# A change to a kernel

A Trainium2 kernel in Tile. Each change is traced through the code before it is run; then its result is given, and at the end why.

## The inputs

From the reference program:

~~~python
D_MODEL = 1024
BATCH = 1
SEQ = 512
DEPTH = 2
DEC_BATCH = 8
DEC_SEQ = 8
PAST_LEN = 256
PAGE_SIZE = 128
BRANCH_WIDTH = D_MODEL // 2
N_BRANCH = 3
S5_WIDTH = BRANCH_WIDTH
S5_GROUP = 16
S5_GROUPS = S5_WIDTH // S5_GROUP
S5_STATE = 64
FOX_HEAD_DIM = 64
FOX_HEADS = BRANCH_WIDTH // FOX_HEAD_DIM
FOX_WIDTH = FOX_HEADS * FOX_HEAD_DIM
Q_BLOCK = 128
SSD_WIDTH = BRANCH_WIDTH
SSD_HEAD_DIM = 64
SSD_HEADS = SSD_WIDTH // SSD_HEAD_DIM
SSD_GROUPS = 2
SSD_STATE = 128
SSD_CONV = 4
SSD_CHUNK = 128
SSD_CONV_DIM = SSD_WIDTH + 2 * SSD_GROUPS * SSD_STATE
D_IN = N_BRANCH * D_MODEL + S5_WIDTH + 3 * FOX_WIDTH + FOX_HEADS + SSD_WIDTH + SSD_CONV_DIM + SSD_HEADS
D_FF = ((8 * D_MODEL // 3 + 127) // 128) * 128
N_EXPERTS = 8
TOP_K = 2
D_FF_EXPERT = D_MODEL
N_DENSE = (DEPTH + 1) // 2
N_MOE = DEPTH // 2
ALPHA = (2 * DEPTH) ** 0.25
BETA = (8 * DEPTH) ** -0.25
LN_EPS = 1e-5
RMS_EPS = 1e-5
kernel_name = 'hybrid_s5_fox_ssd_decoder_step'
~~~

## The kernel

This version passes the check below. Parts that the changes do not touch are left out, as marked.

~~~python
import math
from contextlib import ExitStack, nullcontext
import concourse.bass as bass
import concourse.tile as tile
from concourse import mybir
from concourse._compat import with_exitstack
F32 = mybir.dt.float32
F32R = mybir.dt.float32r
I32 = mybir.dt.int32
U32 = mybir.dt.uint32
AF = mybir.ActivationFunctionType
OP = mybir.AluOpType
AX = mybir.AxisListType
ET = mybir.EngineType
PSUM = bass.MemoryType.PSUM
DRAM = bass.MemoryType.DRAM
P = 128
D = 1024
NP_ = 512
NB, NS = 8, 8
T = NP_ + NB * NS
HF = T // 2
KT = D // P
# ... lines 24 to 26 left out
C_GATE, C_U, C_Q, C_K, C_V, C_FG, C_Z, C_XBC, C_DT = 0, 3072, 3584, 4096, 4608, 5120, 5128, 5640, 6664
DFF = 2816
NE, FE = 8, 1024
CAP = 176
# ... lines 31 to 43 stand in the diff
    act, dve, pool, pe, sp = nc.scalar, nc.vector, nc.gpsimd, nc.tensor, nc.sync
    consts = ctx.enter_context(tc.tile_pool(name="consts", bufs=1))
    wk = ctx.enter_context(tc.tile_pool(name="wk", bufs=2))
    ps = ctx.enter_context(tc.tile_pool(name="ps", bufs=1, space=PSUM))
    dr = ctx.enter_context(tc.tile_pool(name="dr", bufs=1, space=DRAM))
    xx = ctx.enter_context(ExitStack())
# ... lines 50 to 56 stand in the diff
        return U("A", shape, dt, name)
    def SW(name="s"):
        return U("S", [P, 512], F32, name)
    def phase(name, **bufs):
        st_ = ExitStack()
        cur["pool"] = st_.enter_context(tc.tile_pool(name=name, bufs=1, reuse_waits="tile"))
        cur["bufs"] = bufs
        return st_
    def W5(name="w"):
        return U("W", [P, 512], F32, name)
    def V5(name="v"):
        return wk.tile([P, 512], F32, name=name, tag="v5", bufs=4)
    def MM(n=HF, name="mm"):
        return ps.tile([P, 512], F32, name=name, tag="mm", bufs=2)
    def PX(name="px"):
        return ps.tile([P, 512], F32, name=name, tag="px", bufs=2)
    def PA(name="pa"):
        return ps.tile([P, 512], F32, name=name, tag="pa", bufs=1)
    def PF(name="pf"):
        return ps.tile([P, 512], F32, name=name, tag="pf", bufs=2)
    def P5(name="p5"):
        return ps.tile([P, 512], F32, name=name, tag="p5", bufs=1)
    def cp(out, in_):
        return act.activation(out, in_, AF.Copy)
    def mul(e, out, a, b):
        return e.tensor_tensor(out, a, b, op=OP.mult)
# ... lines 83 to 86 left out
    def stt(out, a, s, b, op0, op1):
        dve.scalar_tensor_tensor(out, a, s, b, op0=op0, op1=op1)
# ... lines 89 to 96 left out
    def bc(ap, axis, n):
        u = ap.unsqueeze(axis)
        shp = list(u.shape)
        shp[axis] = n
        return u.to_broadcast(shp)
    def dexp(out, x, n):
        ki_ = wk.tile([P, 80], I32, name="eki", bufs=1)
        f = wk.tile([P, 3, 80], F32, name="ef", bufs=1)
# ... lines 105 to 133 left out
    pidx = consts.tile([P, 1], I32, name="pidx")
    pool.iota(pidx, pattern=[[0, 1]], base=0, channel_multiplier=1)
    pb_i = consts.tile([P, 1], I32, name="pb_i")
    dve.tensor_scalar(pb_i, pidx, 3, None, op0=OP.arith_shift_right)
# ... lines 138 to 182 left out
    dve.tensor_scalar(me_i, pidx, 4, 1, op0=OP.arith_shift_right, op1=OP.bitwise_and)
# ... lines 184 to 193 left out
    sp.dma_start(out=pgt, in_=pt_flat.unsqueeze(0).to_broadcast([P, 16]))
    pgi = []
# ... lines 196 to 198 left out
        dve.tensor_tensor(t, t, pidx.to_broadcast([P, 16]), op=OP.add)
# ... lines 200 to 209 left out
        sp.dma_start(out=xt[:n], in_=src)
    def x_tr(i):
        n = P if i < 4 else 64
        xt = xts[i]
        for k0 in (0, 4):
            pt = (PX, PF)[k0 // 4]("xp")
            pv = pt.rearrange("p (k t) -> p k t", k=4)
            for k in range(4):
                tr(pv[:, k, :n], xt[:n, (k0 + k) * P:(k0 + k + 1) * P], n)
            s = slice(i * P, i * P + n)
            split(xh[:, k0:k0 + 4, s], xl[:, k0:k0 + 4, s], pv[:, :, :n])
# ... lines 221 to 223 left out
    def wload(src, c0, ncol, kt, after=None):
# ... lines 225 to 231 left out
        if after is not None:
            tc.add_manual_dep(i_.ins, after.ins.name, mybir.DependencyInfo(
                mybir.DependencyClass.Sync, mybir.DependencyReason.DATA), reason="gather first")
        return raw
    def wsplit(raw, ncol, kt, e=None):
        w = []
        for a in range(0, kt, 4):
            n = min(4, kt - a)
# ... lines 240 to 245 left out
            if e is None:
# ... lines 247 to 250 left out
            w.append((hi, lo))
        return w
    def mm3(outs, w, kt, x, sls, st=True, sp_=True, m=P):
        for o, s in zip(outs, sls):
            for k in range(kt):
                wh_, wl_ = w[k // 4]
# ... lines 257 to 263 stand in the diff
        for hs in (((0,), (1,)) if by_half else ((0, 1),)):
            for j in range(ncol // P):
                w = wsplit(first.pop(0) if first else wload(src, c0 + j * P, P, kt), P, kt)
                o = [MM()[:, :HF] for h in hs]
                mm3(o, w, kt, x, [HS[h] for h in hs])
# ... lines 269 to 271 left out
    KZ = [dr.tile([4, P, 256], F32, name=f"KZ{l}") for l in range(2)]
    KD = [dr.tile([4, P, 2, 512], F32, name=f"KD{l}") for l in range(2)]
    QD = [dr.tile([4, P, 2, 512], F32, name=f"QD{l}") for l in range(2)]
    VD = [dr.tile([4, P, 512], F32, name=f"VD{l}") for l in range(2)]
    XD = [dr.tile([8, P, T], F32, name=f"XD{l}") for l in range(2)]
    FD = [dr.tile([4, P, T], F32, name=f"FD{l}") for l in range(2)]
    YS = [dr.tile([4, P, T], F32, name=f"YS{l}") for l in range(2)]
    MD = [dr.tile([8, P, T], F32, name=f"MD{l}") for l in range(2)]
    GD = [dr.tile([24, P, T], F32, name=f"GD{l}") for l in range(2)]
    ZD = [dr.tile([4, P, T], F32, name=f"ZD{l}") for l in range(2)]
    CD = [dr.tile([P, 2, 16, 144], F32, name=f"CD{l}") for l in range(2)]
    BD = [dr.tile([P, 16, 2, P], F32, name=f"BD{l}") for l in range(2)]
    UD = [dr.tile([512, 576], F32, name=f"UD{l}") for l in range(2)]
    YD = [dr.tile([512, 576], F32, name=f"YD{l}") for l in range(2)]
    CTD = [dr.tile([8, 512], F32, name=f"CTD{l}") for l in range(2)]
    a8 = [consts.tile([P, 2, 8, 16], F32, name=f"a8{l}") for l in range(2)]
    def cmul(e, orr, oi, ar, ai, br_, bi, t):
        mul(e, orr, ar, br_)
        mul(e, t, ai, bi)
        sub(e, orr, orr, t)
# ... lines 292 to 298 stand in the diff
        for i, nm in enumerate(("s5_lam_re", "s5_lam_im")):
            sp.dma_start(out=lam[:, i, :].rearrange("p (a n) -> p a n", a=2),
                         in_=A[nm][l].rearrange("(a g) n -> g a n", a=2))
        ldt = wk.tile([P, 16], F32, name="ldt", bufs=1)
        for a in range(2):
            sp.dma_start(out=ldt[a * 64:(a + 1) * 64],
                         in_=A["s5_log_dt"][l, a * 16:(a + 1) * 16].unsqueeze(0).to_broadcast([64, 16]))
        dq = wk.tile([P, 4], F32, name="dq", bufs=1)
        dl = lamt[:4, 256:384]
# ... lines 308 to 320 stand in the diff
        bb = s5b[:, 0:512].rearrange("p (i g c) -> p i g c", i=2, g=16)
        cc = s5b[:, 512:1024].rearrange("p (i g c) -> p i g c", i=2, g=16)
        lr, li, dt, th, mag, kf, r, rc, wv, sn, cs, ar, ai, nr, den, qr, qi, t1 = [sm[:, i] for i in range(18)]
# ... lines 324 to 330 left out
        ki = wk.tile([P, 16], I32, name="ki", bufs=1)
# ... lines 332 to 337 left out
        stt(r, kf, -c1, th, OP.mult, OP.add)
        stt(r, kf, -c2, r, OP.mult, OP.add)
        stt(r, kf, -c3, r, OP.mult, OP.add)
        lim = 3.1415925
        for src, off, dst in ((r, 0.0, sn), (r, math.pi / 2, cs)):
# ... lines 343 to 367 left out
        def powers(t, i1):
            tmp = wk.tile([P, 4, 16], F32, name="ptmp", bufs=1)
            for s, n in ((1, 1), (2, 2), (4, 4)):
                o = i1 + s
                m = lambda q: bc(t[:, q, i1 + s - 1, :], 1, n)
                v = lambda q: t[:, q, i1:i1 + n, :]
                cmul(e, t[:, 0, o:o + n, :], t[:, 1, o:o + n, :], m(0), m(1), v(0), v(1), tmp[:, :n])
# ... lines 375 to 390 stand in the diff
        cp(s5b[:, 512:1024], pt)
        bbd = []
        for i in range(2):
            t_ = V5("bbd").rearrange("p (g a c) -> p g a c", g=16, a=2)
            pool.memset(t_, 0.0)
# ... lines 396 to 408 stand in the diff
            mul(en, o0, cr, pr_)
            mul(en, t_, ci, pi_)
            sub(en, o0, o0, t_)
            mul(en, o1, cr, pi_)
            mul(en, t_, ci, pr_)
            stt(o1, o1, -1.0, t_, OP.mult, OP.subtract)
# ... lines 415 to 427 stand in the diff
                    pe.matmul(pt[g * 32:(g + 1) * 32, 0:P], lhsT=bbd[i][:, q * 4 + g].rearrange("p a c -> p (a c)"),
                              rhs=ca[:, i, g, 0:8].rearrange("p t c -> p (t c)"), start=(i == 0), stop=(i == 1))
            kz = wk.tile([P, HF], F32, name="kz", tag="v288", bufs=4)
            pool.memset(kz[:, 0:P], 0.0)
# ... lines 432 to 437 stand in the diff
            for s in range(8):
                act.dma_start(out=uc[a][s * 16:(s + 1) * 16],
                              in_=UD[l].rearrange("(g c) (s k) -> s c g k", c=16, s=8)[7 - s, :, a * 16:(a + 1) * 16])
        V = [UA([P, 16, 73], name=f"V{i}") for i in range(2)]
        s5s = V5("s5s")
        s5f = V5("s5f")
        vs = [s5s[:, i * P:(i + 1) * P].rearrange("p (g b) -> p g b", g=16) for i in range(2)]
        h0 = [s5s[:, (2 + i) * P:(3 + i) * P] for i in range(2)]
        for i, nm in enumerate(("state_s5_re", "state_s5_im")):
            sh = wk.tile([P, HF], F32, name="sh", tag="v288", bufs=4)[:, 0:P]
            for a in range(2):
                act.dma_start(out=sh[:, a * 64:(a + 1) * 64],
                              in_=A[nm][l].rearrange("b (a g) n -> a b g n", a=2)[a])
# ... lines 451 to 455 left out
        for q in range(4):
            bm = UA([P, 4, 2, P], name="bmu")
            act.dma_start(out=bm, in_=BD[l][:, q * 4:q * 4 + 4])
            for i in range(2):
                pt = P5()
                pv = pt[:, :288].rearrange("p (g k) -> p g k", g=4)
# ... lines 462 to 495 left out
        for b in range(1, 8):
            C = [bc(V[i][:, :, 8 + b * 8], 2, 7) for i in range(2)]
# ... lines 498 to 531 left out
        for q in range(4):
# ... lines 533 to 540 left out
            for a in range(2):
                tu = tus[:, a:8:2]
                pt = P5()
                pv = pt[:, :288].rearrange("p (g k) -> p g k", g=4)
# ... lines 545 to 548 left out
                yv = yg[a][:, q * 4:q * 4 + 4, :]
# ... lines 550 to 598 left out
    def load_params(l):
        params_dma(l)
        params_tr(l)
    def params_dma(l):
        prow[l] = rows = V5("prow")[:104, 0:P]
        for nm, r0, n in (("b_gate", R_BG, 24), ("ln1_g", R_L1G, 8), ("ln1_b", R_L1B, 8), ("ln2_g", R_L2G, 8),
                          ("ln2_b", R_L2B, 8), ("ssd_conv_w", R_CW, 32), ("ssd_conv_b", R_CB, 8),
                          ("s5_b_glu", R_GLU, 4), ("ssd_norm_w", R_NW, 4)):
            s = A[nm][l]
            if len(s.shape) == 2:
                s = s.rearrange("a b -> (a b)")
            sp.dma_start(out=rows[r0:r0 + n], in_=s.rearrange("(r c) -> r c", c=P))
        for i, nm in enumerate(("b_fgate", "ssd_dt_bias", "ssd_a_log", "ssd_d")):
            sp.dma_start(out=tokp[l][:, i * 8:(i + 1) * 8], in_=A[nm][l].unsqueeze(0).to_broadcast([P, 8]))
    def params_tr(l):
        rows = prow[l]
        pt = PX()
        tr(pt[:, :104], rows, 104)
        cp(prm[l], pt[:, :104])
        dve.tensor_scalar(prm[l][:, R_BG:R_BG + 24], prm[l][:, R_BG:R_BG + 24], 0.5, None, op0=OP.mult)
        dve.tensor_scalar(prm[l][:, R_CW:R_CB + 8], prm[l][:, R_CW:R_CB + 8], 0.5, None, op0=OP.mult)
        dve.tensor_scalar(prm[l][:, R_NW:R_NW + 4], prm[l][:, R_NW:R_NW + 4], 0.5, None, op0=OP.mult)
# ... lines 621 to 627 stand in the diff
            if h == 0:
                us[j] = wk.tile([P, 8, 72], F32, name="us", tag="xp", bufs=4)
            ov = o.rearrange("p (k s) -> p s k", s=8)
            for a, b, k0 in (((0, 36, 8),), ((0, 28, 44), (28, 36, 0)))[h]:
                cp(us[j][:, :, k0:k0 + b - a], ov[:, :, a:b])
            if h == 1:
                i_ = pool.dma_start(out=UD[l][j * P:(j + 1) * P].rearrange("p (s k) -> p s k", s=8), in_=us[j])
                if j == 0:
                    S["late"] = i_
            for at, f in hooks:
                if (j, h) == at:
                    f()
        colblocks(A["w_in"][l], C_U, 512, 8, X, ev_u, by_half=True, first=first)
    def mixer(l):
        w_in = A["w_in"][l]
        raw = wload_fd(w_in)
        w = wsplit(raw, 16, 8)
        fd = wk.tile([16, T], F32, name="fd", tag="xp", bufs=4)
        o = [MM()[:16, :HF] for h in range(2)]
        mm3(o, w, 8, X, HS, m=16)
        for h in range(2):
            cp(fd[:, HS[h]], o[h])
        pt = PX()
        pv = pt[:, :80].rearrange("p (i c) -> p i c", c=16)
# ... lines 652 to 675 left out
        stt(ss[:, 2], ss[:, 2], 2.0, ss[:, 0], OP.mult, OP.mult)
        lf1 = lf.rearrange("p i a h -> p (i a h)")
        stt(lf1, lf1, 0.0, ss[:, 2], OP.max, OP.add)
# ... lines 679 to 681 left out
        S["lf"] = lf
        cs8 = wk.tile([P, 8, 24], F32, name="cs8", bufs=1)
        pt = PX()
        for j0 in (0, 4):
            cst = W5("cst")
            act.dma_start(out=cst[:24], in_=A["state_conv"][l].rearrange("b j c -> (b j) c")[:, j0 * P:j0 * P + 512])
            for j in range(4):
                tr(pt[:, (j0 + j) * 24:(j0 + j + 1) * 24], cst[:24, j * P:(j + 1) * P], 24)
        cp(cs8.rearrange("p a b -> p (a b)"), pt[:, :192])
# ... lines 691 to 700 stand in the diff
        fillers(l)
        y5 = s5_glu(l, *sg)
        yv = hilo(y5)
        fill_z(l, 4 - NZ[l], NZ[l])
        merge5(l, yv)
    def dense(src, c0, kt, x, hs=(0, 1)):
        w = wsplit(wload(src, c0, P, kt), P, kt)
        o = [MM()[:, :HF] for h in hs]
        mm3(o, w, kt, x, [HS[h] for h in hs])
        return o
    def kqv_fox(l, w_in):
        kS, qS = S["kS"], S["qS"] = [wk.tile([P, 4, 64], F32, name=n, bufs=1) for n in ("kS", "qS")]
        vn = S["vn"] = wk.tile([P, 512], F32, name="vn", bufs=1)
        pool.memset(vn[64:], 0.0)
        vS = wk.tile([P, HF], F32, name="vS", tag="h288", bufs=4)[:, 0:256].rearrange("p (j t) -> p j t", j=4)
        def tok(v, out, D_):
# ... lines 717 to 719 left out
            d = wk.tile([P, T], F32, name="tok", tag="xp", bufs=4)[:, 0:512]
# ... lines 721 to 724 left out
        def kqv(j):
            cs = slice(j * P, (j + 1) * P)
            ov = lambda oi: O[oi][l, 0].rearrange("(i p) h d -> p i (h d)", p=P)[:, :, cs]
            ts = []
# ... lines 729 to 754 left out
        pt = PF()
# ... lines 756 to 759 left out
        pt = PF()
# ... lines 761 to 814 left out
        for hp in range(4):
            if hp < 3:
                kqv(hp + 1)
            else:
                for t, d, oi in ((kS, wk.tile([P, T], F32, name="ks", tag="xp", bufs=4)[:64, 0:512], 9), (vS, vn[:64], 10)):
# ... lines 820 to 824 left out
            for h2 in range(2):
                for i in range(4):
                    pend.append(((hp, i, h2), front(hp, i, h2)))
                    if len(pend) > FLAG:
                        u_, r_ = pend.pop(0)
                        back(*u_, r_)
        for u_, r_ in pend:
            back(*u_, r_)
    def lag(units, front, back, n):
        pend = []
        for u in units:
            pend.append((u, front(*u)))
            if len(pend) > n:
                u_, r_ = pend.pop(0)
# ... lines 839 to 854 stand in the diff
                if l == 0:
                    pool.tensor_copy(lmv[64:, :, k, e], bc(ident[64:, 64:128].rearrange("p (s e q) -> p s e q", s=4, e=2)[:, :, e], 2, 2))
                pool.tensor_tensor(lmv[:64, :, k, e], l4[:, 2 * k:2 * k + 2].unsqueeze(1).unsqueeze(3).to_broadcast([64, 4, 2, 8]),
                                   bc(mq.rearrange("p (s e q) -> p s e q", s=4, e=2)[:, :, e], 2, 2), op=OP.mult)
        yt = U("ST", [P, 512], name="yfs")[:, 0:256].rearrange("p (k b q) -> p k b q", k=4, b=8)
        def front(bp):
# ... lines 861 to 865 left out
            for e in range(2):
                c0 = bp * 16 + e * 8
                dve.tensor_tensor(qbv[:, e, :, e], bc(qS[:, :, c0:c0 + 8], 2, 2),
                                  hm2.unsqueeze(1).unsqueeze(3).to_broadcast([P, 4, 2, 8]), op=OP.mult)
                for g in range(2):
                    dve.tensor_copy(lx[:, g, :, e],
                                    bc(lfp[:, bp * 4 + 2 * e + g].rearrange("p (k h) -> p k h", k=4), 3, 8))
            vpg = {}
            sc = PA()[:, :320]
# ... lines 875 to 956 left out
                xpt[j] = wk.tile([P, 603], F32, name="xp", tag="xp", bufs=4)
# ... lines 958 to 989 left out
    def ssd(l):
# ... lines 991 to 995 left out
        pt = PX()
# ... lines 997 to 1000 left out
        pt = PX()
# ... lines 1002 to 1014 left out
        def front(i):
            n = P if i < 4 else 64
            ts = slice(i * P, i * P + n)
# ... lines 1018 to 1056 left out
        def back(i, r_):
            XC, xdd, bt, yt = r_
            n = P if i < 4 else 64
            ts = slice(i * P, i * P + n)
# ... lines 1061 to 1133 left out
    def ssd_sample(l, adt, XC, xdd, bt, yo, h0s):
        adx = SW("adx")
        pool.tensor_copy(adx[:64].rearrange("p (h d) -> p h d", h=8), bc(adt[:64, 4, :], 2, 64))
        pt = PX()
# ... lines 1138 to 1142 left out
        for g in range(2):
# ... lines 1144 to 1154 left out
            for q in range(2):
# ... lines 1156 to 1167 left out
                for bh in range(2):
# ... lines 1169 to 1171 left out
                    mul(dve, hv, hv, bc(eto[:, hp, bh * 4:bh * 4 + 4], 2, P))
                    add(dve, hv, hv, pt.rearrange("p (b n) -> p b n", b=4))
                act.dma_start(out=hdst[hp], in_=t_)
    def wload_fd(w_in):
        raw = wt_([P, 8, P], F32, "wr")
# ... lines 1177 to 1188 stand in the diff
    def fill_z(l, j0, n):
        def ev_z(j, h, o):
            j += j0
            t_ = wk.tile([P, HF], F32, name="zt_", tag="h288", bufs=4)
            act.activation(t_, o, AF.Tanh, scale=0.5)
            stt(t_, t_, 1.0, o, OP.add, OP.mult)
            act.dma_start(out=ZD[l][j, :, HS[h]], in_=t_)
        if n:
# ... lines 1197 to 1239 stand in the diff
        for j in range(4):
            t = wk.tile([P, T], F32, name="yft", tag="xp", bufs=4)
            pool.dma_start(out=t, in_=FD[l][j])
            split(yh[j // 2][:, j % 2], yl[j // 2][:, j % 2], t)
        return YV(yh, yl)
    def hilo(y):
        yh = [UA([P, 2, T], F32R, name=f"yh{i}") for i in range(2)]
        yl = [UA([P, 2, T], F32R, name=f"yl{i}") for i in range(2)]
# ... lines 1248 to 1251 left out
    def xsum(h, j):
        t = U("XS", [P, HF], F32, name="xsum")
        add(dve if h else pool, t, xh[:, j, HS[h]].bitcast(F32), xl[:, j, HS[h]].bitcast(F32))
        return t
    def psum_(e, tiles, t):
        e.tensor_tensor(t, tiles[0], tiles[1], op=OP.add)
        for x in tiles[2:]:
            e.tensor_tensor(t, t, x, op=OP.add)
    class Norm:
# ... lines 1261 to 1267 left out
        def ready(self, j):
            R = self.R
# ... lines 1270 to 1277 left out
        def finish(self, pr, g0, b0, ecol, out, mid=None):
            R, h = self.R, self.h
# ... lines 1280 to 1288 left out
            pv = PX()
# ... lines 1290 to 1339 left out
    def ffn():
# ... lines 1341 to 1364 left out
        for c, (f0, f1) in enumerate(((0, 8), (8, 15), (15, NF))):
# ... lines 1366 to 1371 left out
            if r is None:
                r = [U("R", [P, 2, T], name=f"rf{i}") for i in range(4)]
            last = f1 == NF
            for hs in (((0,), (1,)) if last else ((0, 1),)):
                nrm = Norm(r, hs[0]) if last else None
                for j in range(8):
                    o = [MM()[:, :HF] for h in hs]
                    for a in range(f0, f1, 8):
                        b = min(a + 8, f1)
                        w = wsplit(wload(wd_[a * P:b * P], j * P, P, b - a), P, b - a)
                        mm3(o, w, b - a, (HV(0, a), HV(1, a)), [HS[h] for h in hs], st=(a == f0), sp_=(b == f1))
                    for h, o_ in zip(hs, o):
                        r_ = r[j // 2][:, j % 2, HS[h]]
                        if c == 0:
                            stt(r_, xsum(h, j), ALPHA, o_, OP.mult, OP.add)
                        else:
                            add(dve, r_, r_, o_)
                    if last:
                        nrm.ready(j)
# ... lines 1391 to 1397 stand in the diff
        mhl = [V2([U("M", [P, 2, T], F32R, name=f"m{q}{i}") for i in range(4)]) for q in "hl"]
        merge(l, yf, ys, mhl)
        mixer_out(l, mhl, out, done)
    with phase("mix0", **MA):
        for i in range(3):
            x_dma(i)
        uw = [wload(A["w_in"][0], C_U + j * P, P, 8) for j in range(2)]
        for i in (3, 4):
# ... lines 1406 to 1423 stand in the diff
    M = {}
    def route_init():
        M["wr"] = U("RW", [P, 8, 8], F32, name="rtw")
        pool.dma_start(out=M["wr"], in_=A["moe_w_router"][0].rearrange("(k p) e -> p k e", p=P))
# ... lines 1428 to 1435 stand in the diff
        M["sw"] = consts.tile([P, 2, 8], F32, name="rsw")
        M["io"] = io = U("W", [P, CAP], F32, name="io")
        pool.iota(io.bitcast(I32), pattern=[[1, CAP]], base=0, channel_multiplier=0)
        pool.tensor_copy(io, io.bitcast(I32))
        M["tl7"] = consts.tile([P, 2], F32, name="tl7")
    def route_prep():
        wb = U("RW", [P, 8, 8], F32, name="rtb")
        mul(dve, wb, M["wr"], bc(prm[1][:, R_L1B:R_L1B + 8], 2, 8))
        mul(dve, M["wr"], M["wr"], bc(prm[1][:, R_L1G:R_L1G + 8], 2, 8))
        pt = PX()
# ... lines 1446 to 1448 left out
    def route_mid(h, o, rs):
        if not h:
            M["lg"] = wk.tile([P, T], F32, name="lg", tag="xp", bufs=4)
        mul(dve, M["lg"][:8, HS[h]], o, rs[:8])
# ... lines 1453 to 1467 left out
    def route():
        sc = U("C", [P, 640], name="rsc")
        pt = PX()
        L = sc[:, 0:40].rearrange("p (a b) -> p a b", a=5)
# ... lines 1472 to 1482 left out
        ef = sc[:, 120:130].rearrange("p (a b) -> p a b", a=2)
# ... lines 1484 to 1494 left out
        pt = PX()
# ... lines 1496 to 1499 left out
        rp = sc[:, 378:388].rearrange("p (a b) -> p a b", a=2)
# ... lines 1501 to 1509 left out
        pl = PX()
        n_ = 0
        for c in range(2):
            for i in range(5):
                s_ = wk.tile([P, CAP], F32R, name="rsel", tag="h288", bufs=4)
                (dve, dve)[i % 2].tensor_scalar(s_, io, rp[:, c, i:i + 1], None, op0=OP.is_equal)
                pe.matmul(pl[:8, 0:CAP], lhsT=oht[:, c, i], rhs=s_, start=(n_ == 0), stop=(n_ == 9))
                n_ += 1
        ps_ = sc[:8, 440:440 + CAP]
        dve.tensor_copy(ps_, pl[:8, 0:CAP])
        pl = PX()
        for q in range(2):
            tr(pl[:CH_, q * 8:q * 8 + 8], ps_[:, q * CH_:(q + 1) * CH_], 8)
        tl = M["tl"]
        dve.tensor_scalar(tl[:CH_].rearrange("p q e -> p (q e)"), pl[:CH_, 0:16], -1.0, 0.0, op0=OP.add, op1=OP.max)
        M["tlx"] = dve.tensor_copy(M["tl7"][:CH_], pl[:CH_, 7:16:8])
        mc = sc[:, 425:426]
        dve.tensor_reduce(mc, pt[:, 64:72], axis=AX.X, op=OP.max)
        last_ = dve.tensor_copy(M["mci"][:, 0:1], mc)
        with tc.issue_after(last_.ins):
            dve.tensor_copy(M["mci"][:, 1:], pt[:, 64:72])
# ... lines 1531 to 1540 stand in the diff
            dexp(de, de, 5)
# ... lines 1542 to 1559 stand in the diff
            pool.indirect_dma_start(out=M["sw"][:CH_, q, e:e + 1], out_offset=None, in_=WT,
                                    in_offset=bass.IndirectOffsetOnAxis(ap=M["tw"][:CH_, q, e:e + 1], axis=0))
    def gather(tl0, tl1, tag="G"):
        g0, g1 = U(tag, [P, D], name="g0"), U(tag, [P, D], name="g1")
        pool.indirect_dma_start(out=g0[:CH_], out_offset=None, in_=X1D,
                                in_offset=bass.IndirectOffsetOnAxis(ap=tl0, axis=0))
        M["g1"] = pool.indirect_dma_start(out=g1[:CH_], out_offset=None, in_=X1D,
                                          in_offset=bass.IndirectOffsetOnAxis(ap=tl1, axis=0))
        return g0, g1
    def tokens(g):
        xe = U("XE", [P, 8, 2, CAP], F32R, name="xe")
        g0, g1 = g
        for k in range(0, 8, 2):
            pt = PX()
            pv = pt[:, :2 * CAP].rearrange("p (k t) -> p k t", k=2)
            for q in range(2):
                for i, g_ in enumerate((g0, g1)):
                    tr(pv[:, q, i * CH_:(i + 1) * CH_], g_[:CH_, (k + q) * P:(k + q + 1) * P], CH_)
            M["xs", k] = split(xe[:, k:k + 2, 0], xe[:, k:k + 2, 1], pv)
        return xe
    def expert(e, xe, dst, hook=None, pre=(), hold=(), last=None, defer=False, sw=None):
# ... lines 1581 to 1591 left out
            t = wk.tile([P, CAP], F32, name=name, tag="h288", bufs=4)
# ... lines 1593 to 1596 left out
        for f in range(8):
# ... lines 1598 to 1607 left out
            u_ = both(ou, "eu")
# ... lines 1609 to 1613 left out
        def back(j, y_):
# ... lines 1615 to 1623 left out
            if dst:
                dve.tensor_scalar(y1[:CH_, js], pt[:CH_, P:2 * P], sw[:CH_, 1], None, op0=OP.mult)
            else:
                act.activation(y1[:CH_, js], pt[:CH_, P:2 * P], AF.Copy, scale=sw[:CH_, 1])
                for q, y in enumerate((y0, y1)):
                    stt(yl[q][:CH_, js], pt[:CH_, q * P:(q + 1) * P], sw[:CH_, q], y[:CH_, js].bitcast(F32),
                        OP.mult, OP.subtract)
        def front(j):
            w = wsplit(wload(wd_, j * P, P, 8), P, 8)
            o = (MM, PF)[j % 2]()[:, :2 * CAP]
            mm2(o, w, he)
            if hook:
                hook(j, (y0, y1), None if dst else yl)
# ... lines 1637 to 1640 left out
            if j:
                back(j - 1, p_)
        def finish():
# ... lines 1644 to 1650 stand in the diff
        return (y0, y1), yl if not dst else None
    def overflow():
        cnt = nc.values_load(M["mci"][0:1, 0:1], min_val=0, max_val=T)
        with tc.If(cnt > CAP):
            dve.memset(M["warm"][:, 0:1], 1.0)
            z = U("CX", [P, D], name="tlz")[:, 0:NE * LT // P].bitcast(I32)
            dve.memset(z, 0)
            pool.dma_start(out=TL.rearrange("(p c) o -> p (c o)", p=P), in_=z)
            for c in range(2):
                for i in range(5):
                    n = P if i < 4 else 64
                    off = bass.IndirectOffsetOnAxis(ap=M["rows"][:n, 0, c, i:i + 1], axis=0)
                    pool.indirect_dma_start(out=TL, out_offset=off, in_=tokid[:n, i:i + 1], in_offset=None)
            z = U("CX", [P, D], name="yoz")
            pool.memset(z, 0.0)
            for i in range(0, NE * NOV * CAP, P):
                (sp, act)[i // P % 2].dma_start(out=YO[i:i + P], in_=z)
            with tc.For_i(0, NE) as e:
                for c in range(NOV):
                    ne = nc.values_load(M["mci"][0:1, bass.ds(e + 1, 1)], min_val=0, max_val=T)
                    with tc.If(ne > (c + 1) * CAP):
                        ti = wk.tile([P, 2], I32, name="ti", bufs=1)
                        r0 = e * LT + (c + 1) * CAP
                        for q in range(2):
                            pool.dma_start(out=ti[:CH_, q:q + 1], in_=TL[bass.ds(r0 + q * CH_, CH_)])
                        expert(e, tokens(gather(ti[:CH_, 0:1], ti[:CH_, 1:2], "CX")),
                               (YO, e * (NOV * CAP) + c * CAP))
            for i in range(5):
                n = P if i < 4 else 64
                xt = U("CX", [P, D], name="cx")
                sp.dma_start(out=xt[:n], in_=X1D[i * P:i * P + n])
# ... lines 1682 to 1701 stand in the diff
        pool.tensor_copy(io, io.bitcast(I32))
        for q in range(2):
            dve.tensor_scalar(sl[:CH_, q], io[:CH_], M["tl7"][:CH_, q:q + 1], None, op0=OP.is_equal)
        M["sl"] = sl
    CH = (slice(0, 512), slice(512, 768), slice(768, 1024))
    def csum(i, c, yy):
        n = P if i < 4 else 64
        xt = M["cx", i]
        pt = (PF if c == 0 or i % 2 else MM)()[:n, 0:CH[c].stop - CH[c].start]
        for q in range(2):
            for v in yy:
                pe.matmul(pt, lhsT=M["sl"][:CH_, q, i * P:i * P + n], rhs=v[q][:CH_, CH[c]],
                          start=(q == 0 and v is yy[0]), stop=(q == 1 and v is yy[1]))
        if c == 0:
            M["cbs", i] = wk.tile([P, 4, 6], F32, name="cbs", bufs=5)
        add(dve, xt[:n, CH[c]], pt, xt[:n, CH[c]])
        for u in range(CH[c].start, CH[c].stop, 256):
            dve.bn_stats(M["cbs", i][:n, u // 256], xt[:n, u:u + 256])
# ... lines 1720 to 1727 left out
    def combine(yy):
# ... lines 1729 to 1731 left out
        for i in range(5):
            n = P if i < 4 else 64
            xt = M["cx", i]
# ... lines 1735 to 1756 left out
    with phase("moe", XE=2, HE=2, G=4, YT=2, CX=5):
# ... lines 1758 to 1763 left out
        with tc.issue_after(M["pl"].ins), tc.issue_after(M["x1"].ins), tc.issue_after(M["tlx"].ins):
            pre = [(lambda w: lambda: w)(wsplit(x, P, 8, pool if i < NPP else None)) for i, x in enumerate(pre[:NPS])] + \
# ... lines 1766 to 1772 left out
        def wsplit2(x):
            with tc.issue_after(M["xs", 2].ins):
                return wsplit(x, P, 8)
        xe_ = {}
        def ahead(e):
            def hook(j, y, yl):
                if j == 1 and e < NE - 1:
                    slot_weights(e + 1)
                if e == NE - 1:
                    combine_part(j, y, yl)
                elif j == 4:
# ... lines 1784 to 1799 stand in the diff
        combine(yy)
_INS = ['x_prompt', 'x_sample', 'cache_k', 'cache_v', 'cache_logf', 'page_table', 'state_s5_re', 'state_s5_im',
        'state_conv', 'state_ssd', 'w_in', 'b_gate', 'b_fgate', 's5_lam_re', 's5_lam_im', 's5_log_dt', 's5_b_re',
        's5_b_im', 's5_c_re', 's5_c_im', 's5_d', 's5_w_glu', 's5_b_glu', 'ssd_conv_w', 'ssd_conv_b', 'ssd_dt_bias',
# ... lines 1804 to 1809 left out
def kernel(**inputs):
# ... lines 1811 to 1816 left out
    arrays, ins = {}, {}
    for name in _INS:
        a = _np.ascontiguousarray(inputs[name])
        arrays[f"in_{name}_dram"] = a
        ins[name] = nc.dram_tensor(f"in_{name}_dram", a.shape, _mybir.dt.from_np(a.dtype), kind="ExternalInput").ap()
# ... lines 1822 to 1826 left out
~~~

## The check

Each version is built for the chip and then run in the instruction-level simulator with its race detector on. The run must end, and the outputs must be finite and agree with the reference within bounds. A version can fail by a data race, a semaphore race, a deadlock, NaN or inf, wrong values, a read of memory that it has not written, or a refusal by the build. The simulator fills memory that was never written with NaN and refuses most reads of bytes that still belong to an earlier tile. Tile gives a tile its slot at its first write; tiles of one tag take their slots in the order in which the code first writes them, while other ready work may be reordered; a deadlock over slots is found when the kernel is built.

## Change 1, to the kernel above

~~~diff
--- before.py
+++ after.py
@@ -31,13 +31,13 @@
 CH_ = CAP // 2
 NOV = -(-(576 - CAP) // CAP)
 LT = (NOV + 1) * CAP
-ZR = (NE - 1) * CAP
 FLAG, SLAG, ZLAG = 3, 1, 1
 CD_ = 768
 NPRE, NPS, NPP = 5, 2, 1
 LAGE = 1
 NZ = (1, 1)
-SPILL = ((0,), (0,))
+SPILL = ((0, 1), (0,))
+GLEAD = 3
 @with_exitstack
 def decoder_step(ctx, tc, A, O):
     nc = tc.nc
@@ -50,7 +50,7 @@
     xp_ = xx.enter_context(tc.tile_pool(name="xx", bufs=1))
     wp = xx.enter_context(tc.tile_pool(name="wp", bufs=2))
     ctx.enter_context(tc.manual_schedule(engines={ET.SP}))
-    cur = {}
+    cur, S = {}, {}
     def U(tag, shape, dt=F32, name="u"):
         return cur["pool"].tile(shape, dt, name=name, tag=tag, bufs=cur["bufs"][tag])
     def UA(shape, dt=F32, name="u"):
@@ -257,7 +257,7 @@
                 a = k % 4
                 pe.matmul(o, lhsT=wh_[:, a, :m], rhs=x[0][:, k, s], start=(st and k == 0), stop=False)
                 pe.matmul(o, lhsT=wh_[:, a, :m], rhs=x[1][:, k, s], start=False, stop=False)
-                pe.matmul(o, lhsT=wl_[:, a, :m], rhs=x[0][:, k, s], start=False, stop=(sp_ and k == kt - 1))
+                S["mm"] = pe.matmul(o, lhsT=wl_[:, a, :m], rhs=x[0][:, k, s], start=False, stop=(sp_ and k == kt - 1))
     HS = (slice(0, HF), slice(HF, T))
     def colblocks(src, c0, ncol, kt, x, evac, by_half=False, first=()):
         first = list(first)
@@ -292,7 +292,7 @@
         mul(e, oi, ar, bi)
         mul(e, t, ai, br_)
         add(e, oi, oi, t)
-    def s5_prep(l):
+    def s5_steps(l):
         e = dve
         lamt = V5("lam")
         lam = lamt[:16, 0:256].rearrange("p (i n) -> p i n", i=2)
@@ -308,13 +308,27 @@
         dv = A["s5_d"][l].rearrange("(a q g c) -> a q g c", a=2, q=4, g=4)
         for a in range(2):
             sp.dma_start(out=dl.rearrange("p (g a c) -> p g a c", g=4, a=2)[:, :, a], in_=dv[a])
+        bl = V5("bl").rearrange("p (i g c) -> p i g c", i=2, c=16)
+        for i, nm in enumerate(("s5_b_re", "s5_b_im")):
+            for a in range(2):
+                sp.dma_start(out=bl[a * 64:(a + 1) * 64, i], in_=A[nm][l, a * 16:(a + 1) * 16].rearrange("g n c -> n g c"))
+        cl = V5("cl").rearrange("p (i g c) -> p i g c", i=2, g=2)
+        for i, nm in enumerate(("s5_c_re", "s5_c_im")):
+            for a in range(2):
+                sp.dma_start(out=cl[:, i, :, a * 64:(a + 1) * 64],
+                             in_=A[nm][l, a * 16:(a + 1) * 16].rearrange("(h g) c n -> (g c) h n", h=2))
+        yield
         pt = P5()
         for i in range(2):
             tr(pt[:, i * 16:(i + 1) * 16], lam[:, i, :], 16)
         tr(pt[:, 32:36], dl, 4)
         s5a = UA([P, 1152], name="s5a")
         s5b = UA([P, 1152], name="s5b")
-        s5t = U("R" if l else "A", [P, 1152], name="s5t")
+        if l:
+            s5t = U("R", [P, 1152], name="s5t")
+            s5u = s5t[:, 576:1088]
+        else:
+            s5t, s5u = U("K", [P, 2, 512], name="s5t").rearrange("p a b -> p (a b)"), U("Q", [P, 512], name="s5u")
         sm = s5a[:, 0:384].rearrange("p (a g) -> p a g", g=16)
         pw = s5a[:, 384:672].rearrange("p (i t g) -> p i t g", i=2, t=9)
         t256 = s5t[:, 0:256].rearrange("p (g c) -> p g c", g=16)
@@ -375,16 +389,7 @@
         powers(pw, 1)
         e.tensor_copy(a8[l][:, :, 0, :], pw[:, :, 8, :])
         powers(a8[l], 0)
-        bl = V5("bl").rearrange("p (i g c) -> p i g c", i=2, c=16)
-        for i, nm in enumerate(("s5_b_re", "s5_b_im")):
-            for a in range(2):
-                sp.dma_start(out=bl[a * 64:(a + 1) * 64, i], in_=A[nm][l, a * 16:(a + 1) * 16].rearrange("g n c -> n g c"))
         cmul(e, bb[:, 0], bb[:, 1], bc(qr, 2, 16), bc(qi, 2, 16), bl[:, 0], bl[:, 1], t256)
-        cl = V5("cl").rearrange("p (i g c) -> p i g c", i=2, g=2)
-        for i, nm in enumerate(("s5_c_re", "s5_c_im")):
-            for a in range(2):
-                sp.dma_start(out=cl[:, i, :, a * 64:(a + 1) * 64],
-                             in_=A[nm][l, a * 16:(a + 1) * 16].rearrange("(h g) c n -> (g c) h n", h=2))
         pt = P5()
         for i in range(4):
             tr(pt[:, i * P:(i + 1) * P], cl[:, i // 2, i % 2, :], P)
@@ -396,13 +401,15 @@
             for a in range(2):
                 pool.tensor_copy(t_[a * 64:(a + 1) * 64, :, a], bb[a * 64:(a + 1) * 64, i])
             bbd.append(t_)
-        for q in range(4):
+        yield
+        cb = {}
+        def tables(q):
             gs = slice(q * 4, q * 4 + 4)
             ca = UA([P, 2, 4, 9, 16], name="ca")
             bm = UA([P, 2, 4, 8, 16], name="bm")
             en = dve
             t_ = s5t[:, 0:576].rearrange("p (g t c) -> p g t c", g=4, t=9)
-            t2_ = s5t[:, 576:1088].rearrange("p (g t c) -> p g t c", g=4, t=8)
+            t2_ = s5u.rearrange("p (g t c) -> p g t c", g=4, t=8)
             cr, ci = bc(cc[:, 0, gs], 2, 9), bc(cc[:, 1, gs], 2, 9)
             pr_, pi_ = [bc(pw[:, i, :, gs].rearrange("p t g -> p g t"), 3, 16) for i in range(2)]
             o0, o1 = ca[:, 0], ca[:, 1]
@@ -415,13 +422,24 @@
             cmul(dve if l else pool, bm[:, 0], bm[:, 1], pr_[:, :, 0:8], pi_[:, :, 0:8],
                  bc(bb[:, 0, gs], 2, 8), bc(bb[:, 1, gs], 2, 8), t2_)
             pool.dma_start(out=CD[l][:, :, gs, :], in_=ca.rearrange("p i g t c -> p i g (t c)"))
-            bo = UA([P, 4, 2, P], name="bo")
+            cb[q] = ca, bm
+        def products(q):
+            gs = slice(q * 4, q * 4 + 4)
+            ca, bm = cb.pop(q)
+            bo = UA([P, 4, 2, P], name="bo") if l else None
             for i in range(2):
                 pt = P5()
                 for g in range(4):
                     tr(pt[:, g * P:(g + 1) * P], bm[:, i, g].rearrange("p s c -> p (s c)"), P)
-                cp(bo[:, :, i, :], pt.rearrange("p (g c) -> p g c", g=4))
-            pool.dma_start(out=BD[l][:, gs], in_=bo)
+                pv = pt.rearrange("p (g c) -> p g c", g=4)
+                if l:
+                    cp(bo[:, :, i, :], pv)
+                else:
+                    bo = W5("bo").rearrange("p (g c) -> p g c", g=4)
+                    cp(bo, pv)
+                    pool.dma_start(out=BD[l][:, gs, i], in_=bo)
+            if l:
+                pool.dma_start(out=BD[l][:, gs], in_=bo)
             pt = P5()
             for g in range(4):
                 for i in range(2):
@@ -432,6 +450,16 @@
             cp(kz[:, P + 16:2 * P], pt[:, 16:P])
             stt(kz[:, P:P + 16], id16, dq[:, q:q + 1], pt[:, 0:16], OP.mult, OP.add)
             pool.dma_start(out=KZ[l][q], in_=kz[:, 0:256])
+        for q in range(4):
+            tables(q)
+            yield
+            if q:
+                products(q - 1)
+                yield
+        products(3)
+    def s5_prep(l):
+        for _ in s5_steps(l):
+            pass
     def s5_scan_and_out(l):
         uc = [UA([P, 16, 72], name=f"uc{i}") for i in range(2)]
         for a in range(2):
@@ -621,7 +649,6 @@
         dve.tensor_scalar(bglu[l], prm[l][:, R_GLU:R_GLU + 4], 0.5, None, op0=OP.mult)
         dexp(tokp[l][:, 16:24], tokp[l][:, 16:24], 8)
         dve.tensor_scalar(tokp[l][:, 16:24], tokp[l][:, 16:24], -1.0, None, op0=OP.mult)
-    S = dict(nc=nc)
     def u_proj(l, hooks=(), first=()):
         us = {}
         def ev_u(j, h, o):
@@ -691,10 +718,13 @@
         S["cs8"] = cs8
         if l:
             u_proj(l)
+        else:
+            for j in range(8):
+                gate_out(l, 0, j)
+                with tc.issue_after(S["mm"].ins):
+                    next(s5g, None)
         conv(l, w_in)
         ssd(l)
-        if l == 0:
-            s5_prep(0)
         kqv_fox(l, w_in)
         sg = s5_scan_and_out(l)
         fox_sample(l)
@@ -839,16 +869,20 @@
                 back(*u_, r_)
         for u_, r_ in pend:
             back(*u_, r_)
+    lfps = {}
+    def gather_logs(l):
+        lfps[l] = lfp = wk.tile([P, 16, 8], F32, name="lfp", bufs=2)
+        clf = A["cache_logf"].rearrange("l n p h -> (l n p) h")
+        for i in range(16):
+            pool.indirect_dma_start(out=lfp[:, i, :], out_offset=None, in_=clf,
+                                    in_offset=bass.IndirectOffsetOnAxis(ap=pgi[l][:, i:i + 1], axis=0))
     def fox_sample(l):
         kS, qS, vn = S["kS"], S["qS"], S["vn"]
         lf = S["lf"]
-        lfp = wk.tile([P, 16, 8], F32, name="lfp", bufs=1)
-        clf = A["cache_logf"].rearrange("l n p h -> (l n p) h")
+        lfp = lfps[l]
         ck = A["cache_k"].rearrange("l n p h d -> (l n p) (h d)")
         cv = A["cache_v"].rearrange("l n p h d -> (l n p) (h d)")
         off = lambda i: bass.IndirectOffsetOnAxis(ap=pgi[l][:, i:i + 1], axis=0)
-        for i in range(16):
-            pool.indirect_dma_start(out=lfp[:, i, :], out_offset=None, in_=clf, in_offset=off(i))
         l4 = lf[:64, 4, 0, :]
         for k in range(4):
             for e in range(2):
@@ -1177,12 +1211,17 @@
         for i, c in enumerate((C_FG, C_DT)):
             sp.dma_start(out=raw[:, :, i * 8:(i + 1) * 8], in_=w_in[:, c:c + 8].rearrange("(k p) c -> p k c", p=P))
         return raw
-    def gate(l, br_, j, tag=None):
+    def gtile(tags=None):
+        if tags:
+            return [U(q, [P, HF], F32, name="gt") for q in tags]
+        t = wk.tile([P, T], F32, name="gt", tag="xp", bufs=4)
+        return [t[:, HS[h]] for h in range(2)] + [t]
+    def gate_out(l, br_, j):
+        act.dma_start(out=GD[l][br_ * 8 + j], in_=gate(l, br_, j)[2])
+    def gate(l, br_, j, tags=None):
         o = dense(A["w_in"][l], br_ * 1024 + j * P, 8, X)
-        t = []
+        t = gtile(tags)
         for h in range(2):
-            t.append(U(tag, [P, HF], F32, name="gt") if tag else
-                     wk.tile([P, HF], F32, name="gt", tag="h288", bufs=4))
             c0 = R_BG + br_ * 8 + j
             act.activation(t[h], o[h], AF.Tanh, scale=0.5, bias=prm[l][:, c0:c0 + 1])
         return t
@@ -1197,43 +1236,49 @@
             colblocks(A["w_in"][l], C_Z + j0 * P, n * P, 8, X, ev_z)
     def fillers(l):
         for br_ in SPILL[l]:
-            for j in range(8):
-                for h, t in enumerate(gate(l, br_, j)):
-                    act.dma_start(out=GD[l][br_ * 8 + j, :, HS[h]], in_=t)
+            for j in range(8 if l or br_ else 0):
+                gate_out(l, br_, j)
         fill_z(l, 0, 4 - NZ[l])
-    def gated(l, br_, j, yv):
+    def gated(l, br_, j, yv, t):
         wb = A[("w_branch_s5", "w_branch_fox", "w_branch_ssd")[br_]][l]
-        tag = "GT" if br_ else None
-        if br_ in SPILL[l]:
-            t = []
-            for h in range(2):
-                t.append(U(tag, [P, HF], F32, name="gt") if tag else
-                         wk.tile([P, HF], F32, name="gt", tag="h288", bufs=4))
-                pool.dma_start(out=t[h], in_=GD[l][br_ * 8 + j, :, HS[h]])
-        else:
-            t = gate(l, br_, j, tag)
         o = dense(wb, j * P, 4, yv)
         for h in range(2):
             stt(t[h], t[h], 1.0, o[h], OP.add, OP.mult)
         return t
     def merge5(l, yv):
         for j in range(8):
-            t = gated(l, 0, j, yv)
-            for h in range(2):
-                act.dma_start(out=MD[l][j, :, HS[h]], in_=t[h])
+            t = gtile()
+            pool.dma_start(out=t[2], in_=GD[l][j])
+            act.dma_start(out=MD[l][j], in_=gated(l, 0, j, yv, t)[2])
     def merge(l, yf, ys, mhl):
+        seq = [(2, j) for j in range(8)] if 1 in SPILL[l] else \
+            [(1, 0), (1, 1), (1, 2)] + [x for j in range(5) for x in ((1, j + 3), (2, j))] + [(2, 5), (2, 6), (2, 7)]
+        ready = {}
+        def gates(n):
+            while seq and len(ready) < n:
+                u = seq.pop(0)
+                ready[u] = gate(l, *u, ("GT", "GT"))
         def front(j):
             m5 = wk.tile([P, T], F32, name="m5", tag="xp", bufs=4)
             pool.dma_start(out=m5, in_=MD[l][j])
-            t = gated(l, 1, j, yf)
+            if 1 in SPILL[l]:
+                t = gtile(("XS", "SQ"))
+                for h in range(2):
+                    pool.dma_start(out=t[h], in_=GD[l][8 + j, :, HS[h]])
+            else:
+                gates(GLEAD)
+                t = ready.pop((1, j))
+            t = gated(l, 1, j, yf, t)
             for h in range(2):
                 add(dve, m5[:, HS[h]], m5[:, HS[h]], t[h])
             return m5
         def back(j, m5):
-            t = gated(l, 2, j, ys)
+            gates(GLEAD)
+            t = gated(l, 2, j, ys, ready.pop((2, j)))
             for h in range(2):
                 add(dve, m5[:, HS[h]], m5[:, HS[h]], t[h])
                 split(mhl[0][:, j, HS[h]], mhl[1][:, j, HS[h]], m5[:, HS[h]])
+        gates(GLEAD)
         lag([(j,) for j in range(8)], front, back, 3)
     def load_yf(l):
         yh, yl = [[U("C", [P, 2, T], F32R, name=f"yf{q}{i}") for i in range(2)] for q in "hl"]
@@ -1391,7 +1436,7 @@
                 if last:
                     nrm.finish(prm[0], R_L2G, R_L2B, 0, to_x)
     MA = dict(A=7, K=1, Q=1, V=1, S=5, SR=7, ST=2, T=3, W=4, CB=2, YO=3)
-    MB = dict(C=8, M=8, W=2, L=2, RW=2, XS=3, SQ=3, GT=4)
+    MB = dict(C=8, M=8, W=2, L=2, RW=2, XS=3, SQ=3, GT=6)
     def mixer_end(l, out, done=None):
         yf = load_yf(l)
         ys = gate_z(l, A["w_in"][l])
@@ -1406,18 +1451,20 @@
             x_dma(i)
         for i in range(3):
             x_tr(i)
-        u_proj(0, (((0, 0), lambda: x_tr(3)), ((1, 0), lambda: x_tr(4)), ((2, 0), lambda: params_dma(0)),
-                   ((0, 1), lambda: params_tr(0))), uw)
+        gather_logs(0)
+        s5g = s5_steps(0)
+        u_proj(0, (((0, 0), lambda: x_tr(3)), ((1, 0), lambda: x_tr(4)), ((1, 0), lambda: params_dma(0)),
+                   ((0, 1), lambda: params_tr(0)), ((1, 1), lambda: next(s5g)), ((1, 1), lambda: next(s5g))), uw)
         mixer(0)
     with phase("mix0b", **MB):
         mixer_end(0, to_x)
     with phase("ffn", A=5, H=10, R=4, L=2, XS=2, SQ=3):
         load_params(1)
         s5_prep(1)
+        gather_logs(1)
         ffn()
     X1D = dr.tile([T, D], F32, name="X1D")
-    X1C = dr.tile([T, D], F32, name="X1C")
-    YB = dr.tile([ZR + 1, D], F32, name="YB")
+    X1C = dr.tile([T + CAP, D], F32, name="X1C")
     WT = dr.tile([T * NE, 1], F32, name="WT")
     YO = dr.tile([NE * NOV * CAP, D], F32, name="YO")
     TL = dr.tile([NE * LT, 1], I32, name="TL")
@@ -1428,8 +1475,12 @@
         brt = consts.tile([P, 8], F32, name="brt")
         pool.dma_start(out=brt, in_=A["moe_b_router"][0].unsqueeze(0).to_broadcast([P, 8]))
         M["brt"] = brt
-        M["rows"] = consts.tile([P, 3, 2, 5], I32, name="rrow")
-        M["wts"] = consts.tile([P, 4, 2, 5], F32, name="rwt")
+        M["rows"] = consts.tile([P, 2, 2, 5], I32, name="rrow")
+        M["wts"] = consts.tile([P, 2, 2, 5], F32, name="rwt")
+        M["ts"] = consts.tile([P, 2, 8], I32, name="rts")
+        M["sl1"] = consts.tile([P, 2], F32, name="rsl1")
+        for q in range(2):
+            dve.tensor_scalar(M["sl1"][:, q:q + 1], pidx, T + 1.0 + q * CH_, None, op0=OP.add)
         M["tl"] = consts.tile([P, 2, 8], I32, name="rtl")
         M["mci"] = consts.tile([P, 1 + NE], I32, name="rmci")
         M["tw"] = consts.tile([P, 2, 8], I32, name="rtw8")
@@ -1531,10 +1582,14 @@
             rows, wts = M["rows"], M["wts"]
             tq = sc[:, 400:410].rearrange("p (a b) -> p a b", a=2)
             stt(rows[:, 0], ef, float(LT), rp, OP.mult, OP.add)
-            dve.tensor_scalar(wts[:, 1], rp, float(CAP), None, op0=OP.is_lt)
-            dve.tensor_scalar(wts[:, 2], rp, float(CAP), None, op0=OP.is_ge)
+            dve.tensor_scalar(wts[:, 1], rp, float(CAP), None, op0=OP.is_ge)
             dve.tensor_scalar(tq, rp, float(-CAP), 0.0, op0=OP.add, op1=OP.max)
-            stt(rows[:, 2], ef, float(NOV * CAP), tq, OP.mult, OP.add)
+            stt(rows[:, 1], ef, float(NOV * CAP), tq, OP.mult, OP.add)
+            v_ = pl[:CH_, 0:16]
+            u_ = sc[:CH_, 440:456]
+            stt(u_.rearrange("p (q e) -> p q e", q=2), v_.rearrange("p (q e) -> p q e", q=2), 0.0, bc(M["sl1"][:CH_], 2, 8),
+                OP.is_equal, OP.mult)
+            stt(M["ts"][:CH_].rearrange("p q e -> p (q e)"), v_, -1.0, u_, OP.add, OP.add)
             wt = wts[:, 0]
             de = sc[:, 410:415]
             sub(dve, de, mx[:, :, 1], mx[:, :, 0])
@@ -1542,18 +1597,13 @@
             dve.tensor_scalar(wt[:, 0], de, 1.0, ALPHA, op0=OP.add, op1=OP.mult)
             dve.reciprocal(wt[:, 0], wt[:, 0])
             mul(dve, wt[:, 1], de, wt[:, 0])
-            mul(dve, wts[:, 2], wts[:, 2], wt)
+            mul(dve, wts[:, 1], wts[:, 1], wt)
             for c in range(2):
                 mul(dve, tmp[:, c], oh[:, c], bc(wt[:, c], 2, 8))
             add(dve, tmp[:, 0], tmp[:, 0], tmp[:, 1])
             wtv = WT.rearrange("(t e) o -> t (e o)", e=8)
             act.dma_start(out=wtv[0:512].rearrange("(i p) e -> p i e", p=P), in_=tmp[:, 0, 0:4])
             act.dma_start(out=wtv[512:T], in_=tmp[:64, 0, 4])
-            dve.tensor_scalar(wts[:, 3], ef, NE - 1.0, None, op0=OP.is_lt)
-            mul(dve, wts[:, 1], wts[:, 1], wts[:, 3])
-            stt(tq, ef, float(CAP), rp, OP.mult, OP.add)
-            stt(tq, tq, float(-ZR), wts[:, 1], OP.add, OP.mult)
-            dve.tensor_scalar(rows[:, 1], tq, float(ZR), None, op0=OP.add)
             stt(M["tw"][:CH_], tl[:CH_], 8.0, bc(e8f[:CH_], 1, 2), OP.mult, OP.add)
     def slot_weights(e):
         for q in range(2):
@@ -1644,7 +1694,11 @@
             back(7, r_)
             if dst:
                 for q, y in enumerate((y0, y1)):
-                    act.dma_start(out=dst[0][bass.ds(dst[1] + q * CH_, CH_)], in_=y[:CH_])
+                    if sw is None:
+                        act.dma_start(out=dst[0][bass.ds(dst[1] + q * CH_, CH_)], in_=y[:CH_])
+                    else:
+                        pool.indirect_dma_start(out=X1C, in_=y[:CH_], in_offset=None, compute_op=OP.add,
+                                                out_offset=bass.IndirectOffsetOnAxis(ap=M["ts"][:CH_, q, e:e + 1], axis=0))
         if defer:
             return finish
         finish()
@@ -1682,20 +1736,14 @@
                 for c in range(2):
                     gt = U("CX", [P, D], name="cg")
                     pool.indirect_dma_start(out=gt[:n], out_offset=None, in_=YO,
-                                            in_offset=bass.IndirectOffsetOnAxis(ap=M["rows"][:n, 2, c, i:i + 1], axis=0))
-                    stt(xt[:n], gt[:n], M["wts"][:n, 2, c, i:i + 1], xt[:n], OP.mult, OP.add)
+                                            in_offset=bass.IndirectOffsetOnAxis(ap=M["rows"][:n, 1, c, i:i + 1], axis=0))
+                    stt(xt[:n], gt[:n], M["wts"][:n, 1, c, i:i + 1], xt[:n], OP.mult, OP.add)
                 sp.dma_start(out=X1C[i * P:i * P + n], in_=xt[:n])
     def combine_start():
-        rows = M["rows"]
         for i in range(5):
             n = P if i < 4 else 64
             M["cx", i] = xt = U("CX", [P, D], name="cx")
-            sp.dma_start(out=xt[:n], in_=X1C[i * P:i * P + n])
-        for c in range(2):
-            for i in range(5):
-                n = P if i < 4 else 64
-                pool.indirect_dma_start(out=M["cx", i][:n], out_offset=None, in_=YB, compute_op=OP.add,
-                                        in_offset=bass.IndirectOffsetOnAxis(ap=rows[:n, 1, c, i:i + 1], axis=0))
+            pool.dma_start(out=xt[:n], in_=X1C[i * P:i * P + n])
         sl = U("HE", [P, 2, T], F32R, name="sl")
         io = wk.tile([P, T], F32, name="io", tag="xp", bufs=4)
         pool.iota(io.bitcast(I32), pattern=[[1, T]], base=1, channel_multiplier=0)
@@ -1784,16 +1832,13 @@
                     xe_[e + 1] = tokens(nxt)
             return hook
         fin = None
-        z = U("CX", [P, D], name="zr")
-        pool.memset(z[:1], 0.0)
-        pool.dma_start(out=YB[ZR:ZR + 1], in_=z[:1])
         for e in range(NE):
             xe = xe_[e] if e else tokens(nxt)
             if e == 0:
                 slot_weights(0)
             if e < NE - 1:
                 nxt = gather(*tls(e + 1))
-            fin = expert(e, xe, (YB, e * CAP) if e < NE - 1 else None, ahead(e),
+            fin = expert(e, xe, True if e < NE - 1 else None, ahead(e),
                          pre if e == 0 else (), hold if e == 0 else (),
                          fin if e < NE - 1 else (lambda f=fin: (f(), combine_start())), e < NE - 1, M["sw"][:, :, e:e + 1])
         yy = fin
~~~

### Trace

1. The hunks, in order.
 - Constants: `ZR` goes, `SPILL[0]` becomes `(0, 1)`, `GLEAD = 3` arrives.
 - `S` is created early, and `mm3` records `S["mm"]`.
 - `s5_prep` becomes the generator `s5_steps`, with the `bl`/`cl` loads moved up. At l=0 the scratch moves to tags "K" and "Q". The q loop is split into `tables(q)` and `products(q)`, run one step apart; `bo` is a "W" tile at l=0 and an "A" tile at l=1.
 - `mixer(0)` interleaves eight gates with `next(s5g, None)`.
 - `gather_logs` moves the log gathers out; `lfp` has bufs 2.
 - Gates use "xp" or "GT"; `merge` gets a lead of three; GT goes from 4 to 6.
 - MoE: experts 0 to 6 add into `X1C` by scattered accumulate at `M["ts"]`; `YB` goes; `X1C` grows to T + CAP rows.

2. Generator count at l=0. The yields are: after the loads (1), after `bbd` (2), `tables(0)` (3), `tables(1)` (4), `products(0)` (5), then 6 and 7 for q=2, 8 and 9 for q=3, and then the end. The hooks at `(1, 1)` call `next` twice and the mixer calls it eight times: ten in all. The tenth runs `products(3)` and ends. The tables are therefore complete before `conv`.

3. "v5" slots at l=0 (bufs 4), up to the second step: `prow`, `lam`, `bl`, `cl`, then the two `bbd`. `prow` is read by `params_tr(0)` at hook `(0, 1)`, before the steps at `(1, 1)`. `lam` is read by the first transposes of the second step, before `bbd`. Each later tile finds a slot whose readers stand earlier in the code.

4. "A" slots at l=0, where `MA` has `A=7`. First writes in the generator: s5a, s5b, ca0, bm0, ca1, bm1, ca2 fill seven. At l=0 `bo = W5("bo")` takes no "A" slot. The peak of live tiles is s5a, s5b and two ca/bm pairs, which is 6 of 7.

5. Does the same order fit at l=1? `s5_prep(1)` runs the whole generator under `with phase("ffn", A=5, H=10, R=4, L=2, XS=2, SQ=3)`, so "A" has five slots. The scratch is `U("R", [P, 1152], name="s5t")`, outside "A". First writes of the tag in code order:
 - s5a: slot 1. It holds `pw`, which every `tables(q)` reads.
 - s5b: slot 2. It holds `bb` and `cc`, read by every `tables(q)`.
 - ca0: slot 3; bm0: slot 4, in `tables(0)`.
 - ca1: slot 5, in `tables(1)`. The generator has not run `products(0)`, which is called only after `tables(q)` with q=1.
 - bm1: sixth tile, also in `tables(1)`, no free slot.
 - bo: seventh tile, `UA([P, 4, 2, P], name="bo") if l else None`, in `products(0)`.

6. Can any of the five be released before bm1 is written? s5a and s5b are needed until `tables(3)`. ca1 is needed by `products(1)`. ca0 is read by the matmuls with `rhs=ca[:, i, g, 0:8]...` near the end of `products(0)`. bm0 is read by the transposes there, for i=0 and i=1. Only ca0 or bm0 could go, so the question is whether reordering could run `products(0)` ahead of bm1's first write.

7. Inside `products(0)`, i=0 transposes bm0 into `P5()`, whose tag has `bufs=1`. The i=1 transposes need that PSUM slot again, which is released after `cp(bo[:, :, i, :], pv)`. That copy is the first write of `bo`, an "A" tile. Tiles of a tag are first written in code order, so bo must follow bm1; apart from the order, all five slots are occupied and bo could not be given one either.

8. The cycle closes. bm1 waits for a release of bm0 or ca0. bm0's release waits for the i=1 transposes, which wait for the P5 slot. That slot waits for the copy into bo, and bo waits for bm1 and for a slot. ca0 is later still: its matmuls take the P5 tile after i=1's copy. In the previous order ca, bm, bo of one q made exactly 2 + 3 = 5 tiles; the lag now needs two pairs live plus bo, 7 against 5. The phase line is unchanged context, so nothing raises the count.

9. The remaining places: `merge` with GT=6. `gates(3)` holds 3 × 2 tiles. Each `back` consumes its pair before the next `gates` call writes a new one. For l=1 the list (1,0), (1,1), (1,2), (1,3), (2,0), (1,4), (2,1) … matches `lag` with n=3, whose first `back(0)` follows `front(3)`. At l=0 gate 1 comes from `GD` through "XS" and "SQ", written by `fillers`. The four live `m5` tiles match "xp" bufs 4.

10. Scatter indices: a filled slot gives v − 1, the token. An empty slot gives −1 + T + 1 + q·88 + p = 576 + 88q + p, at most 751, inside 752 rows. A token occurs once per expert, so indices within one DMA are distinct, as the Trainium skill's DMA page requires of accumulating scatters. Successive accumulates share the Tile DRAM tile `X1C`, and Tile orders them.

11. Pad rows 576 to 751 of `X1C`: no diff line writes them, and no unchanged line could, as the tile had T rows before. An accumulate reads its destination, so an empty slot adds onto NaN there. `combine_start` reads only rows below 576, so NaN does not reach the outputs by that path. Whether the simulator objects to the read itself is not shown; it would in any case occur only when the program runs.

12. Ranking. The slot cycle in `s5_prep(1)` is certain on every schedule and is found while the kernel is built, before anything runs. The unwritten pad rows come second and are only possible. The expected outcome is a reported deadlock over the "A" slots of the "ffn" phase, at the first write of bm for q=1.

Verdict before the run: it deadlocks (chance of passing: 4 in 100).

### Result

The version deadlocked.

~~~text
DeadlockException: Deadlock detected!
Tile sh_17326 (needed by I-17327, InstDMACopy from kernel.py::477) is waiting for a slot of tag 'v288' of pool 'wk' (bufs=4); all of that tag's slots are held by kz_9205, kz_9248, kz_9291, kz_9319.
Tile p5_9189 (needed by I-9190, InstMatmult from kernel.py::204) is waiting for a slot of tag 'p5' (without tag= or offset=, a tile's tag is its name) of pool 'ps' (bufs=1); all of that tag's slots are held by p5_9183.
Tile bm_9168 (needed by I-9175, InstTensorTensor from kernel.py::82) is waiting for a slot of tag 'A' of pool 'ffn' (bufs=5); all of that tag's slots are held by bm_9153, ca_9152, ca_9167, s5a_9013, s5b_9014.
Tile xsum_11007 (needed by I-11008, InstTensorTensor from kernel.py::84) is waiting for a slot of tag 'XS' of pool 'ffn' (bufs=2); all of that tag's slots are held by xsum_10941, xsum_10944.
Tile rf3_10484 (needed by I-10943, InstTensorScalarPtr from kernel.py::88) is waiting for a slot of tag 'R' of pool 'ffn' (bufs=4); all of that tag's slots are held by rf0_10481, rf1_10482, rf2_10483, s5t_9015.
Tile mm_10947 (needed by I-10959, InstMatmult from kernel.py::258) is waiting for a slot of tag 'mm' (without tag= or offset=, a tile's tag is its name) of pool 'ps' (bufs=2); all of that tag's slots are held by mm_10881, mm_10882.
Tile wh_11075 (needed by I-11077, InstActivation from kernel.py::80) is waiting for a slot of tag 'wh' (without tag= or offset=, a tile's tag is its name) of pool 'wp' (bufs=4); all of that tag's slots are held by wh_10951, wh_10955, wh_11015, wh_11019.
Tile wr_11275 (needed by I-11276, InstDMACopy from kernel.py::231) is waiting for a slot of tag 'wr' (without tag= or offset=, a tile's tag is its name) of pool 'wp' (bufs=3); all of that tag's slots are held by wr_11073, wr_11144, wr_11204.
If the tiles on a line above must be live at the same time, raise bufs= for their tag or give some of them another tag.
[cut]
~~~

## Why change 1 failed

Another version passed the same check. Against the failing version:

~~~diff
--- before.py
+++ after.py
@@ -453,10 +453,8 @@
         for q in range(4):
             tables(q)
             yield
-            if q:
-                products(q - 1)
-                yield
-        products(3)
+            products(q)
+            yield
     def s5_prep(l):
         for _ in s5_steps(l):
             pass
@@ -721,7 +719,9 @@
         else:
             for j in range(8):
                 gate_out(l, 0, j)
-                with tc.issue_after(S["mm"].ins):
+                if j % 2:
+                    with tc.issue_after(S["mm"].ins):
+                        next(s5g)
                     next(s5g, None)
         conv(l, w_in)
         ssd(l)
@@ -1454,7 +1454,7 @@
         gather_logs(0)
         s5g = s5_steps(0)
         u_proj(0, (((0, 0), lambda: x_tr(3)), ((1, 0), lambda: x_tr(4)), ((1, 0), lambda: params_dma(0)),
-                   ((0, 1), lambda: params_tr(0)), ((1, 1), lambda: next(s5g)), ((1, 1), lambda: next(s5g))), uw)
+                   ((2, 0), lambda: next(s5g)), ((0, 1), lambda: params_tr(0)), ((1, 1), lambda: next(s5g)), ((3, 1), lambda: next(s5g))), uw)
         mixer(0)
     with phase("mix0b", **MB):
         mixer_end(0, to_x)
~~~

The message reports that `bm_9168` waits for tag 'A' of pool 'ffn' (bufs=5). The other rule that decides it stands in the check above: tiles of one tag are first written in code order.

`s5_prep(1)` drains the generator under `A=5`. `tables(0)` and `tables(1)` come before `products(0)`, so s5a, s5b, ca0, bm0 and ca1 fill the five slots, and bm1 is sixth. The message names exactly those holders: `s5a_9013`, `s5b_9014`, `ca_9152`, `bm_9153`, `ca_9167`.

A slot can come free only through `products(0)`. Its i=0 PSUM tile, likely `p5_9183`, is released by `cp(bo[:, :, i, :], pv)`. At l=1 `bo` is itself a `UA` tile, seventh in the order. So `p5_9189` (tag 'p5', bufs=1) waits, bm0 and ca0 stay held, and the circle closes. The other lines ('XS', 'R', 'mm', 'wh', 'wr', 'v288') are likely work stuck behind it; `rf3_10484` waits with `s5t_9015` among its holders.

Before the change one loop body did ca, bm and bo of a single q: 2 + 3 = 5 tiles. The repair's `products(q)` directly after `tables(q)` restores that order at `A=5`, which cures the cycle. Its other two hunks only regroup the `next(s5g)` calls at l=0: three in the hooks instead of two, and in the mixer two after every second gate, of which one stands outside `tc.issue_after`. At l=0 `bo = W5("bo")` keeps bo out of "A".

On a chip. The build stops while the instructions are being ordered, so no program exists and nothing reaches a chip.

The trace in hindsight. Steps 5 to 8 decided it. Recounted: bm1 is the sixth "A" tile against five slots, bo the seventh, and the lagged order needs 2 + 4 + 1 = 7. The result bears out step 7's PSUM link too: `p5_9189` waits while `p5_9183` holds the only 'p5' slot.

Step 11's second doubt, the pad rows of `X1C` that no printed line writes, is still in the passing version, since its diff leaves `X1C` and `M["ts"]` alone. That version passed, so the doubt did not fail the check there, although empty slots must have arisen: 576 tokens with two experts each make 1152 entries, and experts 0 to 6 have 7 × 176 = 1232 slots. The merge and scatter lines of steps 9 and 10 also stand in it.

To carry over. When a loop that produces and consumes tiles is split so that the next round's tiles are written before the last round is consumed, recount each tag's slots in first-write order for every phase that runs the code. Include tiles that the consumer itself writes from the same tag: here the l=0 phase had room and the l=1 phase had not.
